# A change to a kernel

A Trainium2 kernel in raw Bass. Each change is traced through the code before it is run; then its result is given, and at the end why.

## The inputs

From the reference program:

~~~python
D_MODEL = 1024
BATCH = 1
SEQ = 256
DEPTH = 1
DEC_BATCH = 1
DEC_SEQ = 2048
PAST_LEN = 128
MIX_POOL = D_MODEL // 4
MIX_LRU = D_MODEL // 2
MIX_CONV = D_MODEL // 4
MIX_WIDTH = MIX_POOL + MIX_LRU + MIX_CONV
IN_COLS = MIX_POOL + 2 * MIX_LRU + 2 * MIX_CONV
POOL_WINDOWS = (2, 4, 8, 16)
POOL_GROUPS = len(POOL_WINDOWS)
POOL_GROUP_WIDTH = MIX_POOL // POOL_GROUPS
LRU_HEADS = 8
LRU_HEAD_DIM = MIX_LRU // LRU_HEADS
LRU_CONV_WIDTH = 4
RG_C = 8.0
CONV_WIDTH = 31
CONV_GROUPS = 4
N_EXPERTS = 16
CAPACITY_FACTOR = 2
D_FF_EXPERT = 11 * D_MODEL // 8
RMS_EPS = 1e-6
GN_EPS = 1e-5
kernel_name = 'hybrid_pool_rglru_conformer_ec_encoder'
~~~

The reference program's inputs, by name, type and shape:

~~~text
x_prompt: float32 [1, 256, 1024]
x_sample: float32 [1, 2048, 1024]
norm1_g: float32 [1, 1024]
w_in: float32 [1, 1024, 1792]
pool_w: float32 [1, 4, 64, 64]
pool_scale: float32 [1, 256]
lru_conv_w: float32 [1, 4, 512]
lru_conv_b: float32 [1, 512]
lru_wa: float32 [1, 2, 8, 64, 64]
lru_ba: float32 [1, 2, 512]
lru_wx: float32 [1, 2, 8, 64, 64]
lru_bx: float32 [1, 2, 512]
lru_lambda: float32 [1, 2, 512]
conv_dw_w: float32 [1, 31, 256]
conv_dw_b: float32 [1, 256]
conv_gn_g: float32 [1, 256]
conv_gn_b: float32 [1, 256]
conv_pw_w: float32 [1, 256, 256]
conv_pw_b: float32 [1, 256]
w_out: float32 [1, 1024, 1024]
norm2_g: float32 [1, 1024]
router_w: float32 [1, 1024, 16]
exp_w_gate: float32 [1, 16, 1024, 1408]
exp_w_up: float32 [1, 16, 1024, 1408]
exp_w_down: float32 [1, 16, 1408, 1024]
final_g: float32 [1024]
~~~

## The kernel

This version passes the check below. Parts that the changes do not touch are left out, as marked.

~~~python
from contextlib import ExitStack
import concourse.bass as bass
from concourse import mybir
F32 = mybir.dt.float32
F32R = mybir.dt.float32r
BF16 = mybir.dt.bfloat16
I32 = mybir.dt.int32
ALU = mybir.AluOpType
ACT = mybir.ActivationFunctionType
AX = mybir.AxisListType
P = 128
D = 1024
KD = D // P
SAMPLE, PROMPT = 2048, 256
T = SAMPLE + PROMPT
NT = T // P
ST = SAMPLE // P
PTL = PROMPT // P
E = 16
FF = 11 * D // 8
KF = FF // P
CAP_S = 2 * SAMPLE // E
CAP_P = 2 * PROMPT // E
SLOTS = CAP_S + CAP_P
PITCH = 320
BLK = 32
NB = SLOTS // BLK
NLRU = 4
RMS_EPS = 1e-6
GN_EPS = 1e-5
PAD = 16
ROW = PAD + SAMPLE + PAD + PROMPT + PAD
LO, HI = PAD, ROW - PAD
SEQ = [(PAD, SAMPLE), (PAD + SAMPLE + PAD, PROMPT)]
SEG = [(512 * s, PAD + 512 * s, 512) for s in range(SAMPLE // 512)] + [(SAMPLE, SEQ[1][0], PROMPT)]
NS = len(SEG)
C_IDENT, C_MEAN, C_TRI, C_ONES, C_SAME, C_IOTA = 0, 128, 256, 384, 512, 640
C_ID = 896
C_EDGE = C_ID + 2 * NT
C_INVW = C_EDGE + 32
C_CAP = C_INVW + 2
C_PART = C_CAP + 2 * E
C_N = C_PART + 2
V_DW = 0
V_DWB = V_DW + 62
V_GNG = V_DWB + 2
V_GNB = V_GNG + 2
V_PWB = V_GNB + 2
V_PSC = V_PWB + 2
V_LRU = V_PSC + 2
L_CW, L_CB, L_BA, L_BX, L_LAM, L_N = 0, 4, 5, 7, 9, 11
V_N = V_LRU + NLRU * L_N
RAW, SPLIT = 6, 5
AHEAD = SPLIT - 1
CHUNKS = 2 * KF + KD
PER_SLOT = CHUNKS // RAW
PARTS = P // CAP_P
QD = D // PARTS
LATE = 4 * (4 * NT * E + 2 * 2 * E + 4 * NT + 6 * P) + 2 * (6 * NT * E + 3 * P) + 768
GELU_K = 1.5957691216057308
def wait(eng, sem, value):
    if isinstance(value, int) and value <= 0:
        return
    eng.wait_ge(sem, value)
def apart(eng, passed):
    eng.sem_inc(passed, 1)
class Steps:
    def __init__(self, eng, sem):
        self.eng, self.sem, self.base, self.n = eng, sem, 0, 0
    def done(self, ins):
        ins.then_inc(self.sem, 1)
        self.n += 1
    def wait(self):
        self.eng.wait_ge(self.sem, self.base + self.n)
    def link(self, ins):
        self.done(ins)
        self.wait()
    def enter(self, i, per):
        self.start = self.base + self.n
        self.base, self.n, self.per = self.start + i * per, 0, per
    def leave(self, count):
        assert self.n == self.per, (self.n, self.per)
        self.base, self.n = self.start + count * self.per, 0
def encoder_layer(nc, x, consts, vecs, norm1_g, w_in, pool_w, lru_wa, lru_wx, conv_pw_w, w_out,
                  norm2_g, router_w, w_gate, w_up, w_down, final_g, y):
    ctx = ExitStack()
    with ctx:
        sem_of = lambda name: ctx.enter_context(nc.semaphore(name))
# ... lines 89 to 91 left out
            def __init__(self, at):
                self.at = at
            def take(self, name, shape, dt):
                size = 2 if dt == BF16 else 4
                for n in shape[1:]:
                    size *= n
                t = nc.alloc_sbuf_tensor_at(name, shape, dt, offset=self.at)
                self.at = -(-(self.at + size) // 32) * 32
                assert self.at <= limit, (name, self.at, limit)
                return t
        keep = Region(base)
        cst = keep.take("cst", [P, C_N], F32)
# ... lines 104 to 132 left out
        rows = lower.take("rows", [P, 12, ROW], F32)
# ... lines 134 to 200 left out
        ps = ctx.enter_context(nc.psum_tensor("ps", [P, 8, 512], F32))
        mixed = nc.dram_tensor("mixed", [D, T], F32, kind="Internal").ap()
        resid = nc.dram_tensor("resid", [T, D], F32, kind="Internal").ap()
        resid_parts = resid.rearrange("t (q n) -> (t q) n", n=QD)
        tokens = nc.dram_tensor("tokens", [T, D], F32, kind="Internal").ap()
        token_parts = tokens.rearrange("t (q n) -> (t q) n", n=QD)
        def turned(ap, first=0, count=KD):
            ap = ap.rearrange("p (q k i) -> p q k i", q=PARTS, k=KD)
            return ap[:, :, first:first + count, :].rearrange("p q k i -> p k q i")
        def straight(ap, count=KD):
            return ap.rearrange("p (k q i) -> p k q i", q=PARTS, k=count)
        def gain_of(v):
            return v.rearrange("(k q i) -> q k i", q=PARTS, k=KD)
# ... lines 214 to 221 left out
        act_step, dve_step, pool_step = sem_of("act_step"), sem_of("dve_step"), sem_of("pool_step")
# ... lines 223 to 226 left out
        rows_zeroed = sem_of("rows_zeroed")
        w_ld = [sem_of(f"w_ld{p}") for p in range(2)]
        seg_full, seg_out = sem_of("seg_full"), sem_of("seg_out")
# ... lines 230 to 234 left out
        pooled = sem_of("pooled")
# ... lines 236 to 267 left out
        PER_L = 6
        FIRST_W = [10, 12, 11, 13, 0, 1, 2, 6]
        FIRST_G = [G_A0, G_G0, G_A1, G_G1, G_P0, G_P1, G_U, G_GT]
        x_rows = lambda t: x[bass.ds(t * P, P), :]
        def wo_in(k):
            if k % 4 < 2:
                return w_ring[:, k % 4, :, :].rearrange("p k n -> p (k n)")
            return rows[:, 7, (k % 4 - 2) * D:(k % 4 - 1) * D]
        W_USED0 = SPLIT
        REL0 = PER_REL = KF + KD
        HH0 = 2
        def over_tiles(e, body, step=None, per=0):
            for t in range(2):
                body(t, t, 0)
            with e.Fori(0, NT // 2 - 2) as i:
                if step:
                    step.enter(i, per)
                for p in range(2):
                    body(2 * i + 2 + p, p, i + 1)
                if step:
                    step.leave(NT // 2 - 2)
            for t in range(NT - 2, NT):
                body(t, t % 2, t // 2)
        def ring_tiles(e, body, step=None, per=0):
            for t in range(2):
                body(t, t, 0)
            with e.Fori(0, (NT - 2) // 4) as i:
                if step:
                    step.enter(i, per)
                for q in range(4):
                    body(4 * i + q + 2, (q + 2) % 4, i + (q + 2) // 4)
                if step:
                    step.leave((NT - 2) // 4)
        block = ctx.enter_context(nc.Block())
        @block.sync
        def _(sp_eng):
            e = sp_eng
            w_tile = lambda c: w_in.rearrange("(k p) n -> p k n", p=P)[:, :, bass.ds(c * P, P)]
            def w_load(n, c):
                if n >= 2:
                    e.wait_ge(seg_full, NS * (FIRST_G[n - 2] + 1))
                e.dma_start(w_ring[:, n % 2, :, :], w_tile(c)).then_inc(w_ld[n % 2], 16)
            def n1_load(t, q):
                wait(e, n1_hr, t - 3)
                apart(e, passed)
                e.dma_start(n1_x[:, q, :], x_rows(t)).then_inc(n1_xld[q], 16)
            n1_load(0, 0)
            e.dma_start(gain_a[:], norm1_g.partition_broadcast(P)).then_inc(gain_a_ld, 16)
            e.dma_start(cst[:], consts).then_inc(cst_ld, 16)
            for t in range(1, 4):
                n1_load(t, t)
# ... lines 319 to 326 left out
            def bd_load(l):
                for d in range(2):
                    for h in range(2):
                        for g, src in ((0, lru_wa), (1, lru_wx)):
                            e.dma_start(bd_w[64 * h:64 * h + 64, 2 * d + g, 64 * h:64 * h + 64],
                                        src[d, bass.ds(2 * l + h, 1), :, :].rearrange("a i j -> i (a j)")
                                        ).then_inc(bdw_ld, 16)
# ... lines 334 to 342 left out
            def store_row(src, tile, s):
                for (c0, n), t0 in zip(SEQ, (0, SAMPLE)):
                    e.dma_start(mixed[bass.ds(tile * P, P), t0:t0 + n], rows[:, src, c0:c0 + n]
                                ).then_inc(mix_st[s], 16)
            e.wait_ge(seg_out, NS * (G_PM0 + 1))
            store_row(10, 0, 0)
            e.wait_ge(seg_out, NS * (G_PM1 + 1))
            store_row(11, 1, 1)
            e.wait_ge(seg_out, NS * (G_PW0 + 1))
            store_row(2, 6, 2)
            e.wait_ge(seg_out, NS * (G_PW1 + 1))
            store_row(4, 7, 3)
            with e.Fori(0, NLRU - 1) as l:
# ... lines 356 to 379 left out
            def s3_load(t, p):
                wait(e, mi_lo, t - 1)
                apart(e, passed)
                e.dma_start(mix_in[:, p, :, :], mix_v[:, :, bass.ds(t * P, P)]).then_inc(mi_ld[p], 16)
                wait(e, s3_sd, t - 1)
                apart(e, passed)
                e.dma_start(s3_x[:, p, :], x_rows(t)).then_inc(s3x_ld[p], 16)
            def resid_store(t, p):
                e.wait_ge(resid_r, 2 * t + 2)
                apart(e, passed)
                e.dma_start(resid[bass.ds(t * P, P), :], s3_r[:, p, :]).then_inc(resid_st[p], 16)
            def tokens_store(t, p):
                e.wait_ge(s3_hr, t + 1)
                apart(e, passed)
                e.dma_start(tokens[bass.ds(t * P, P), :], s3_h[:, p, :]).then_inc(tok_st[p], 16)
            def chunk_src(ex, n):
                if n < 2 * KF:
                    w = (w_gate, w_up)[n % 2][bass.ds(ex, 1), :, (n // 2) * P:(n // 2 + 1) * P]
                    return w.rearrange("a (k p) n -> p (a k) n", p=P)
                w = w_down[bass.ds(ex, 1), :, (n - 2 * KF) * P:(n - 2 * KF + 1) * P]
                return w.rearrange("a (k p) n -> p (a k) n", p=P)
            def chunk_load(ex, n):
                k = KD if n < 2 * KF else KF
                e.dma_start(raw[:, n % RAW, 0:k * P].rearrange("p (k n) -> p k n", k=k),
                            chunk_src(ex, n)).then_inc(raw_ld[n % RAW], 16)
# ... lines 405 to 428 left out
            with e.Fori(0, E - 1) as ex:
                for n in range(CHUNKS):
                    e.wait_ge(lo_done, CHUNKS * ex + n + 1)
                    apart(e, passed)
                    m = n + RAW
                    chunk_load(ex + m // CHUNKS, m % CHUNKS)
            for n in range(CHUNKS - RAW):
                e.wait_ge(lo_done, CHUNKS * (E - 1) + n + 1)
                chunk_load(E - 1, n + RAW)
            e.wait_ge(added, 16 * NB * E)
            def f_load(t, q):
                wait(e, f_y, t - 3)
                apart(e, passed)
                e.dma_start(fin_x[:, q, :], resid[bass.ds(t * P, P), :]).then_inc(fx_ld[q], 16)
            def f_store(t, p):
                e.wait_ge(f_y, t + 1)
                apart(e, passed)
                e.dma_start(y[bass.ds(t * P, P), :], fin_y[:, p, :]).then_inc(f_st[p], 16)
# ... lines 447 to 456 left out
                f_load(t + 4, t % 4)
            for t in range(NT - 4, NT):
                f_store(t, t % 2)
            for p in range(2):
                e.wait_ge(f_st[p], 16 * NT // 2)
                e.wait_ge(resid_st[p], 16 * NT // 2)
                e.wait_ge(tok_st[p], 16 * NT // 2)
        @block.gpsimd
        def _(pool):
            e = pool
            step = Steps(e, pool_step)
            e.memset(bd_w[:], 0.0).then_inc(bd_zeroed, 1)
            e.memset(bd_pool[:], 0.0).then_inc(bd_zeroed, 1)
            for c in (0, PAD + SAMPLE, ROW - PAD):
                e.memset(rows[:, 0:9, c:c + PAD], 0.0).then_inc(rows_zeroed, 1)
            e.wait_ge(n1_tr, NT)
            for c in (0, PAD + SAMPLE, ROW - PAD):
                e.memset(rows[:, 9:12, c:c + PAD], 0.0).then_inc(rows_zeroed, 1)
            half = slice(64, 128)
            Z, A, B = (10, 11), 6, 9
            for i in range(2):
                z = rows[:, Z[i], :]
                e.wait_ge(seg_out, NS * (G_P0 + i + 1))
                e.wait_ge(rows_zeroed, 6)
                a, b = rows[:, A, :], rows[:, B, :]
                step.link(e.tensor_tensor(a[:, 1:ROW], z[:, 0:ROW - 1], z[:, 1:ROW], ALU.add))
                if i == 0:
                    step.link(e.tensor_tensor(b[half, 2:ROW - 1], a[half, 1:ROW - 2],
                                              a[half, 3:ROW], ALU.add))
                else:
                    step.link(e.tensor_tensor(b[:, 2:ROW - 1], a[:, 1:ROW - 2], a[:, 3:ROW], ALU.add))
                    step.link(e.tensor_tensor(a[:, 4:ROW - 3], b[:, 2:ROW - 5], b[:, 6:ROW - 1], ALU.add))
                    step.link(e.tensor_tensor(b[half, 8:ROW - 7], a[half, 4:ROW - 11],
                                              a[half, 12:ROW - 3], ALU.add))
                step.link(e.tensor_copy(a[half, LO:HI], b[half, LO:HI]))
                for c0, n in SEQ:
                    for first, c in ((0, c0), (8, c0 + n - 8)):
                        edge = cst[:, C_EDGE + 16 * i + first:C_EDGE + 16 * i + first + 8]
                        step.done(e.tensor_tensor(a[:, c:c + 8], a[:, c:c + 8], edge, ALU.mult))
                step.wait()
                step.link(e.tensor_scalar(a[:, LO:HI], a[:, LO:HI], cst[:, C_INVW + i:C_INVW + i + 1],
                                          None, ALU.mult))
                e.tensor_tensor(z[:, LO:HI], a[:, LO:HI], z[:, LO:HI], ALU.subtract).then_inc(pooled, 1)
                e.wait_ge(pooled, i + 1)
            e.wait_ge(gn_out, 2)
            e.wait_ge(seg_full, NS * (G_PW1 + 1))
            e.memset(rows[:, 0:6, PAD + SAMPLE:PAD + SAMPLE + PAD], 0.0).then_inc(rows_zeroed, 1)
            mid = slice(LO, HI)
            with e.Fori(0, NLRU) as l:
                e.wait_ge(ge_arg, l + 1)
                e.tensor_tensor(rows[:, 6, mid], rows[:, 6, mid], rows[:, 8, mid], ALU.mult).then_inc(ge_out, 1)
                for d in range(2):
                    e.wait_ge(seg_out, NS * (G_LOOP + PER_L * l + 2 * d + 2))
                    it = rows[:, 1 + 3 * d, mid]
                    e.tensor_tensor(it, it, rows[:, 9, mid], ALU.mult).then_inc(lru_i, 1)
                e.wait_ge(ge_sig, l + 1)
                e.tensor_tensor(rows[:, 8, mid], rows[:, 8, mid], rows[:, 6, mid], ALU.mult).then_inc(ge_out, 1)
            def gather(nx):
                e.wait_ge(list_ready, nx + 1)
                if not (isinstance(nx, int) and nx == 0):
                    e.wait_ge(x_turned, 3 * nx)
                apart(e, passed)
                for c in range(NB):
                    e.indirect_dma_start(gathered[:, c, :], None, token_parts,
                                         bass.IndirectOffsetOnAxis(ap=idx_next[:, c:c + 1], axis=0)
                                         ).then_inc(x_got[c // 3], 16)
                for g in range(3):
                    e.wait_ge(x_got[g], 48 * nx + 48)
            def pool_expert(ex, last):
                e.tensor_copy(idx_cur[:], idx_next[:]).then_inc(list_moved, 1)
                e.tensor_copy(gate_cur[:], gate_next[:]).then_inc(list_moved, 1)
# ... lines 528 to 530 left out
                for c in range(NB):
                    e.wait_ge(y_out, NB * ex + c + 1)
                    apart(e, passed)
                    e.indirect_dma_start(resid_parts, bass.IndirectOffsetOnAxis(ap=idx_cur[:, c:c + 1], axis=0),
                                         y_rows[:, c, :], None, compute_op=ALU.add).then_inc(added, 16)
                e.wait_ge(added, 16 * NB * (ex + 1))
                e.sem_inc(rows_free, 1)
# ... lines 538 to 546 left out
        def _(act):
            e = act
            step = Steps(e, act_step)
            def rms(x_ap, junk, which, q, ready):
                one = slice(q, q + 1)
                step.link(e.activation(junk, x_ap, ACT.Square, accum_out=ssq[:, which, one]))
                e.activation(sdev[:, which, one], ssq[:, which, one], ACT.Sqrt, bias=RMS_EPS,
                             scale=1.0 / D).then_inc(ready, 1)
            def n1_evac(t, p):
                e.wait_ge(n1_tr, t + 1)
                apart(e, passed)
                e.activation(normT[:, 0:4, bass.ds(t * P, P)],
                             ps[:, 4 + 2 * p, :].rearrange("p (k n) -> p k n", n=P), ACT.Identity
                             ).then_inc(n1_eva, 1)
            def n1_tile(t, q, k):
                p = q % 2
                e.wait_ge(n1_xld[q], 16 * k + 16)
                rms(n1_x[:, q, :], n1_sq[:], 0, q, n1_sd)
                if not (isinstance(t, int) and t == 0):
                    n1_evac(t - 1, 1 - p)
# ... lines 567 to 573 left out
            def evac(g, row, func, between=(), **kw):
                for s, (t0, c0, n) in enumerate(SEG):
                    e.wait_ge(seg_full, NS * g + s + 1)
                    e.activation(rows[:, row, c0:c0 + n], ps[:, s, 0:n], func, **kw).then_inc(seg_out, 1)
                    for at, work in between:
                        if at == s:
                            work()
            V, C, S = (0, 3), (2, 4), (1, 5)
            def gn_square(i):
                for s, (t0, c0, n) in enumerate(SEG):
                    e.wait_ge(centred, NS * i + s + 1)
                    e.activation(rows[:, V[i], c0:c0 + n], rows[:, C[i], c0:c0 + n],
                                 ACT.Square).then_inc(squared, 1)
            def gn_scale(i):
                evac((G_VAR0, G_VAR1)[i], V[i], ACT.Ln, bias=GN_EPS)
                e.wait_ge(seg_out, NS * ((G_VAR0, G_VAR1)[i] + 1))
                e.activation(rows[:, V[i], LO:HI], rows[:, V[i], LO:HI], ACT.Exp, scale=-0.5
                             ).then_inc(gn_norm, 1)
            def gn_affine(i):
                g, b = vec[:, V_GNG + i:V_GNG + i + 1], vec[:, V_GNB + i:V_GNB + i + 1]
                e.wait_ge(gn_sil, i + 1)
                step.link(e.activation(rows[:, S[i], LO:HI], rows[:, C[i], LO:HI], ACT.Sigmoid,
                                       scale=g, bias=b))
                e.activation(rows[:, C[i], LO:HI], rows[:, C[i], LO:HI], ACT.Identity, scale=g, bias=b
                             ).then_inc(gn_aff, 1)
            def bd_high(l):
                e.wait_ge(bdw_ld, 16 * 8 * (l + 1))
                if not (isinstance(l, int) and l == 0):
                    e.wait_ge(seg_full, NS * (G_LOOP + PER_L * (l - 1) + 4))
                e.activation(bd_parts[:, 0, :, :], bd_w[:], ACT.Copy).then_inc(bd_hi, 1)
            def u_high(l):
                e.wait_ge(u_conv, l + 1)
                e.activation(u_parts[:, 0, LO:HI], rows[:, 9, LO:HI], ACT.Copy).then_inc(u_hi, 1)
            e.wait_ge(rows_zeroed, 3)
            evac(G_A0, 0, ACT.Identity)
            evac(G_G0, 1, ACT.Sigmoid)
# ... lines 610 to 630 left out
            for s in (2, 3):
                e.wait_ge(mix_st[s], 32)
            e.wait_ge(rows_zeroed, 7)
            e.wait_ge(sp_set, 2)
            def wo_high(*ks):
                for k in ks:
                    e.wait_ge(wo_ld[k % 4], 16 * (k // 4 + 1))
                    e.activation(wo_h[:, k, :], wo_in(k), ACT.Copy).then_inc(wo_hi, 1)
            def lru_tile(l, last):
                at = lambda n: vec_l[:, n:n + 1]
                spc = lambda k, d: sp_l[:, k - 5, d:d + 1]
# ... lines 642 to 644 left out
                def gate(d, k):
                    off = (L_BA, L_BX)[k]
                    for s, (t0, c0, n) in enumerate(SEG):
                        e.wait_ge(seg_full, NS * (g0 + 2 * d + k) + s + 1)
                        e.activation(rows[:, 3 * d + k, c0:c0 + n], ps[:, s, 0:n], ACT.Sigmoid,
                                     bias=at(off + d)).then_inc(seg_out, 1)
                gate(0, 0)
                gate(0, 1)
# ... lines 653 to 655 left out
                e.wait_ge(ge_out, 2 * l + 1)
                e.activation(rows[:, 6, LO:HI], rows[:, 6, LO:HI], ACT.Sigmoid).then_inc(ge_sig, 1)
                if last:
                    wo_high(2, 3)
                gate(1, 1)
                e.wait_ge(seg_out, NS * (g0 + 4))
                for d in range(2):
                    r, ex = rows[:, 3 * d, LO:HI], rows[:, 3 * d + 2, LO:HI]
# ... lines 664 to 682 left out
            def mix_hi(t, p, k):
                e.wait_ge(mi_ld[p], 16 * k + 16)
                wait(e, out_full, 2 * (t - 1))
                e.activation(mix_h[:, p, :, :], mix_in[:, p, :, :], ACT.Copy).then_inc(mi_hi, 1)
            def s3_evac(t, p):
                e.wait_ge(s3_tr, t + 1)
                wait(e, rt_full, t - 1)
                e.activation(s3_hT[:, p, 0:4, :], ps[:, 4, :].rearrange("p (k n) -> p k n", n=P),
                             ACT.Identity).then_inc(s3_eva, 1)
            def s3_tile(t, p, k):
                if not (isinstance(t, int) and t == NT - 1):
                    mix_hi(t + 1, 1 - p, k + p)
                if not (isinstance(t, int) and t == 0):
                    s3_evac(t - 1, 1 - p)
                e.wait_ge(resid_r, 2 * t + 2)
                rms(s3_r[:, p, :], s3_x[:, p, :], 1, p, s3_sd)
# ... lines 699 to 702 left out
            e.activation(aff[:], aff[:], ACT.Exp).then_inc(sm_exp, 1)
            def high(ex, m):
                e.wait_ge(raw_ld[m % RAW], 16 * (PER_SLOT * ex + m // RAW + 1))
                e.wait_ge(w_used, CHUNKS * ex + m + 1)
                k = KD if m % CHUNKS < 2 * KF else KF
                e.activation(w_h[:, m % SPLIT, 0:k * P], raw[:, m % RAW, 0:k * P], ACT.Copy
                             ).then_inc(hi_done, 1)
            def x_high(nx, g):
                e.wait_ge(x_turned, 3 * nx + 3)
                if not (isinstance(nx, int) and nx == 0):
                    e.wait_ge(w_used, W_USED0 + CHUNKS * (nx - 1) + 2 * KF)
                e.activation(x_h[:, 4 * g:4 * g + 4, 0:SLOTS], xT[:, 4 * g:4 * g + 4, :], ACT.Copy
                             ).then_inc(xh_done, 1)
            def scaled_rows(ex):
                e.wait_ge(rel, REL0 + PER_REL * (ex + 1))
                e.wait_ge(list_moved, 2 * ex + 2)
                for c in range(NB):
                    e.activation(y_rows[:, c, :], y_rows[:, c, :], ACT.Copy, scale=gate_cur[:, c:c + 1]
                                 ).then_inc(y_out, 1)
            def act_expert(ex, last):
                for n in range(CHUNKS):
                    if not (last and n + AHEAD >= CHUNKS):
                        high(ex, n + AHEAD)
                    if n < 2 * KF and n % 2 == 0:
                        j = n // 2
                        e.wait_ge(w_used, W_USED0 + CHUNKS * ex + n + 1)
                        e.wait_ge(rel, REL0 + PER_REL * ex + j - 1)
                        e.activation(sig[:, j % 2, :], ps[:, 2 * (j % 2), 0:SLOTS], ACT.Sigmoid
                                     ).then_inc(sig_done, 1)
                    if 2 <= n <= 2 * KF and n % 2 == 0:
                        j = n // 2 - 1
                        e.wait_ge(rel, REL0 + PER_REL * ex + j + 1)
                        e.activation(h_h[:, j, 0:SLOTS], hid[:, j % 2, :], ACT.Copy).then_inc(hh_done, 1)
                    if n in (2 * KF + 1, 2 * KF + 2) and not last:
                        x_high(ex + 1, n - 2 * KF - 1)
                scaled_rows(ex)
            e.wait_ge(out_full, 2 * NT)
            for m in range(AHEAD):
                high(0, m)
            for g in range(2):
                x_high(0, g)
            with e.Fori(0, E - 1) as ex:
                act_expert(ex, False)
            act_expert(E - 1, True)
            def f_tile(t, q, k):
                e.wait_ge(fx_ld[q], 16 * k + 16)
                rms(fin_x[:, q, :], fin_sq[:], 2, q, f_sd)
            ring_tiles(e, f_tile, step, 4)
        @block.tensor
        def _(pe):
            e = pe
            e.sem_inc(w_used, W_USED0)
            e.wait_ge(cst_ld, 16)
            def turn(bank, src, cols=(0, 4)):
                for k in range(*cols):
                    c = (k - cols[0]) * P
                    ins = e.transpose(ps[:, bank, c:c + P], src(k), ident)
                return ins
            def n1_tile(t, p, k):
                e.wait_ge(n1_hr, t + 1)
                wait(e, n1_eva, t - 1)
                wait(e, n1_evd, t - 1)
                src = lambda k: n1_h[:, p, k * P:(k + 1) * P]
                turn(4 + 2 * p, src, (0, 4))
                turn(5 + 2 * p, src, (4, 8)).then_inc(n1_tr, 1)
# ... lines 768 to 783 left out
            def segments(g, mats):
                for s, (t0, c0, n) in enumerate(SEG):
                    wait(e, seg_out, NS * (g - 1) + s + 1)
                    pairs = mats(s, t0, c0, n)
                    for m, (lhs, rhs) in enumerate(pairs):
                        ins = e.matmul(ps[:, s, 0:n], lhs, rhs, start=m == 0, stop=m == len(pairs) - 1)
                    ins.then_inc(seg_full, 1)
                return ins
            def z_tile(g, n_tile, between=(), done=0):
                slot = n_tile % 2 if isinstance(n_tile, int) else n_tile[1]
                for s, (t0, c0, n) in enumerate(SEG):
                    if s < done:
                        continue
                    wait(e, seg_out, NS * (g - 1) + s + 1)
                    for k in range(KD):
                        ins = e.matmul(ps[:, s, 0:n], w_ring[:, slot, k, :], normT[:, k, t0:t0 + n],
# ... lines 800 to 804 left out
            def z_first(g, n, between=()):
                e.wait_ge(w_ld[n % 2], 16 * (n // 2 + 1))
                z_tile(g, n, between)
            def mean_of(i, *segs):
                e.wait_ge(conv_done, i + 1)
                for s in segs:
                    t0, c0, n = SEG[s]
                    q = NS * i + s
                    wait(e, centred, q - 2)
                    e.matmul(ps[:, 5 + q % 3, 0:n], mean_w, rows[:, (2, 4)[i], c0:c0 + n],
                             start=True, stop=True).then_inc(mean_full, 1)
            def var_of(i):
                for s, (t0, c0, n) in enumerate(SEG):
                    wait(e, seg_out, NS * ((G_VAR0, G_VAR1)[i] - 1) + s + 1)
                    e.wait_ge(squared, NS * i + s + 1)
                    e.matmul(ps[:, s, 0:n], mean_w, rows[:, (0, 3)[i], c0:c0 + n],
                             start=True, stop=True).then_inc(seg_full, 1)
# ... lines 822 to 831 left out
            for i in range(2):
                e.wait_ge(pooled, i + 1)
                segments(G_PM0 + i, lambda s, t0, c0, n: [(bd_pool[:, i, :], rows[:, 10 + i, c0:c0 + n])])
            e.wait_ge(gn_out, 2)
            for j in range(2):
                segments(G_PW0 + j, lambda s, t0, c0, n: [
                    (pw_sb[:, i, j * P:(j + 1) * P], rows[:, (0, 3)[i], c0:c0 + n]) for i in range(2)])
            def lru_tile(l, last):
                e.wait_ge(bd_lo, l + 1)
                e.wait_ge(u_lo, l + 1)
# ... lines 842 to 854 left out
            def out_half(t, p, h):
                cols = slice(512 * h, 512 * h + 512)
                n = 0
                for k in range(KD):
                    for lhs, rhs in ((mix_l, wo_h), (mix_h, wo_l), (mix_h, wo_h)):
                        n += 1
                        ins = e.matmul(ps[:, 2 * p + h, :], lhs[:, p, k, :], rhs[:, k, cols],
                                       start=n == 1, stop=n == 3 * KD)
                ins.then_inc(out_full, 1)
            def s3_turn(t, p):
                e.wait_ge(s3_hr, t + 1)
                wait(e, s3_eva, t)
                wait(e, s3_evd, t)
                src = lambda k: s3_h[:, p, k * P:(k + 1) * P]
                turn(4, src, (0, 4))
                turn(5, src, (4, 8)).then_inc(s3_tr, 1)
            def s3_logits(t, p):
                e.wait_ge(s3_eva, t + 1)
                e.wait_ge(s3_evd, t + 1)
                wait(e, logit_r, t)
                for k in range(KD):
                    ins = e.matmul(ps[:, 6, 0:E], s3_hT[:, p, k, :], router[:, k, :],
                                   start=k == 0, stop=k == KD - 1)
                ins.then_inc(rt_full, 1)
            def s3_tile(t, p, k):
                first = isinstance(t, int) and t == 0
                e.wait_ge(mi_lo, t + 1)
                wait(e, resid_r, 2 * (t - 1))
                out_half(t, p, 0)
                if isinstance(t, int) and t == 1:
                    e.wait_ge(gain_b_ld, 16 * 36)
                if not first:
                    s3_turn(t - 1, 1 - p)
                out_half(t, p, 1)
                if not first:
                    s3_logits(t - 1, 1 - p)
# ... lines 891 to 895 left out
            def count(mask):
                for c, tiles in ((0, range(ST)), (E, range(ST, NT))):
                    for t in tiles:
                        ins = e.matmul(ps[:, 7, c:c + E], ones_bf[:], mask[:, t, :],
                                       start=t == tiles[0], stop=t == tiles[-1])
                return ins
# ... lines 902 to 915 left out
            def ranks(mask):
                e.matmul(ps[:, 6, 0:NT * E], tri_bf[:], mask[:].rearrange("p t e -> p (t e)"),
                         start=True, stop=False, skip_group_check=True)
                for first, end in ((0, ST), (ST, NT)):
                    for t in range(first, end - 1):
                        n = end - 1 - t
                        ins = e.matmul(ps[:, 6, (t + 1) * E:end * E].rearrange("p (t e) -> p t e", e=E),
                                       ones_bf[:], mask[:, t:t + 1, :].to_broadcast([P, n, E]),
                                       start=False, stop=True, skip_group_check=True)
                return ins
# ... lines 926 to 930 left out
            def slot_list(nx):
                e.wait_ge(oh_ready, 2 * nx + 2)
                wait(e, list_ready, nx)
                for c, tiles, n in ((0, range(ST), NB - 1), (NB - 1, range(ST, NT), 1)):
                    for t in tiles:
                        ins = e.matmul(ps[:, 4, 5 * c:5 * c + 5 * n], onehot[:, t, :],
                                       placed[:, t, 0:n, :].rearrange("p c n -> p (c n)"),
                                       start=t == tiles[0], stop=t == tiles[-1])
                ins.then_inc(list_mm, 1)
            def pe_expert(ex, last):
                for n in range(CHUNKS):
                    e.wait_ge(lo_done, CHUNKS * ex + n + 1)
                    slot = n % SPLIT
                    wh = lambda k: w_h[:, slot, k * P:(k + 1) * P]
                    wl = lambda k: w_l[:, slot, k * P:(k + 1) * P]
                    if n < 2 * KF:
# ... lines 947 to 950 left out
                        if n % 2 == 0:
                            e.wait_ge(rel, REL0 + PER_REL * ex + (j - 1 if j >= 2 else 2 * j - 2))
                        m = 0
                        for k in range(KD):
# ... lines 955 to 982 left out
        def _(dve):
# ... lines 984 to 988 left out
            def normed(out, x_ap, gain, which, q, before):
                one = slice(q, q + 1)
                step.link(e.reciprocal(rstd[:, which, one], sdev[:, which, one]))
                before()
                return e.scalar_tensor_tensor(out=out, in0=x_ap, scalar=rstd[:, which, one], in1=gain[:],
                                              op0=ALU.mult, op1=ALU.mult)
            def n1_evac(t, p):
                e.wait_ge(n1_tr, t + 1)
                e.tensor_copy(normT[:, 4:8, bass.ds(t * P, P)],
                              ps[:, 5 + 2 * p, :].rearrange("p (k n) -> p k n", n=P)).then_inc(n1_evd, 1)
            def n1_tile(t, q, k):
                p = q % 2
                e.wait_ge(n1_sd, t + 1)
                normed(n1_h[:, p, :], n1_x[:, q, :], gain_a, 0, q,
                       lambda: wait(e, n1_tr, t - 1)).then_inc(n1_hr, 1)
                if not (isinstance(t, int) and t == 0):
                    n1_evac(t - 1, 1 - p)
# ... lines 1006 to 1008 left out
            e.wait_ge(vec_ld, 16)
            e.tensor_copy(tri_bf[:], cst[:, C_TRI:C_TRI + P]).then_inc(bf_set, 1)
            e.tensor_copy(ones_bf[:], cst[:, C_ONES:C_ONES + P]).then_inc(bf_set, 1)
            e.tensor_copy(iota_bf[:], cst[:, C_IOTA:C_IOTA + BLK]).then_inc(bf_set, 1)
            e.tensor_copy(moving[:, :, 0:2], cst[:, C_ID:C_ID + 2 * NT].rearrange("p (t c) -> p t c", c=2)
                          ).then_inc(bf_set, 1)
            e.memset(list_sb[:], 0.0).then_inc(bf_set, 1)
            S = lambda k: sp[:, k, :, :]
# ... lines 1017 to 1029 left out
            step.link(e.scalar_tensor_tensor(out=S(7), in0=S(4), scalar=2.0, in1=S(7),
                                             op0=ALU.mult, op1=ALU.add))
            e.tensor_scalar(S(5), S(7), 4.0, None, ALU.mult).then_inc(sp_set, 1)
            e.tensor_scalar(S(6), S(7), -8.0, None, ALU.mult).then_inc(sp_set, 1)
            mid = slice(LO, HI)
            V, C, G = (0, 3), (2, 4), (1, 5)
            def centre(i, *segs):
                for s in segs:
                    t0, c0, n = SEG[s]
                    q = NS * i + s
                    e.wait_ge(mean_full, q + 1)
                    seg = rows[:, C[i], c0:c0 + n]
                    e.tensor_tensor(seg, seg, ps[:, 5 + q % 3, 0:n], ALU.subtract).then_inc(centred, 1)
            for i in range(2):
                e.wait_ge(seg_out, NS * (2 * i + 2))
                v, c = V[i], C[i]
                e.tensor_tensor(rows[:, v, mid], rows[:, v, mid], rows[:, 1, mid], ALU.mult).then_inc(glu, 1)
                e.wait_ge(glu, i + 1)
                tap = lambda k: vec[:, V_DW + 31 * i + k:V_DW + 31 * i + k + 1]
# ... lines 1049 to 1063 left out
            def lru_conv(l):
                at = lambda n: vec[:, bass.ds(V_LRU + l * L_N + n, 1)]
                u, c = rows[:, 7, :], rows[:, 9, mid]
                step.link(e.tensor_scalar(c, u[:, LO - 2:HI - 2], at(L_CW), at(L_CB), ALU.mult, ALU.add))
                for k in range(1, 4):
                    ins = e.scalar_tensor_tensor(out=c, in0=u[:, LO - 2 + k:HI - 2 + k], scalar=at(L_CW + k),
                                                 in1=c, op0=ALU.mult, op1=ALU.add)
                    if k < 3:
                        step.link(ins)
                    else:
                        ins.then_inc(u_conv, 1)
                e.wait_ge(bd_hi, l + 1)
                e.tensor_tensor(bd_parts[:, 1, :, :], bd_w[:], bd_parts[:, 0, :, :].bitcast(F32), ALU.subtract
                                ).then_inc(bd_lo, 1)
                e.wait_ge(u_hi, l + 1)
                e.tensor_tensor(u_parts[:, 1, mid], c, u_parts[:, 0, mid].bitcast(F32), ALU.subtract
                                ).then_inc(u_lo, 1)
            def gn_mult(i):
                e.wait_ge(gn_norm, i + 1)
                e.wait_ge(centred, NS * (i + 1))
                e.tensor_tensor(rows[:, C[i], mid], rows[:, C[i], mid], rows[:, V[i], mid], ALU.mult
                                ).then_inc(gn_sil, 1)
            def gn_silu(i):
                e.wait_ge(gn_aff, i + 1)
                e.tensor_tensor(rows[:, V[i], mid], rows[:, C[i], mid], rows[:, G[i], mid], ALU.mult
                                ).then_inc(gn_out, 1)
            gn_mult(0)
            centre(1, 0, 1, 2, 3, 4)
            gn_silu(0)
            gn_mult(1)
            gn_silu(1)
            e.wait_ge(seg_out, NS * (G_U + 1))
            e.wait_ge(pooled, 2)
            lru_conv(0)
            def wo_low(*ks):
                for k in ks:
                    e.wait_ge(wo_hi, k + 1)
                    e.tensor_tensor(wo_l[:, k, :], wo_in(k), wo_h[:, k, :].bitcast(F32), ALU.subtract
                                    ).then_inc(wo_lo, 1)
            def lru_tile(l, last):
                e.wait_ge(seg_out, NS * (G_LOOP + PER_L * l))
                step.link(e.tensor_tensor(rows[:, 6, mid], rows[:, 8, mid], rows[:, 8, mid], ALU.mult))
                e.tensor_scalar(rows[:, 6, mid], rows[:, 6, mid], GELU_K * 0.044715, GELU_K, ALU.mult, ALU.add
                                ).then_inc(ge_arg, 1)
                if last:
                    wo_low(0, 1, 2, 3)
                for d in range(2):
                    r, ex = rows[:, 3 * d, mid], rows[:, 3 * d + 2, mid]
                    e.wait_ge(gate_t, 2 * l + d + 1)
                    step.link(e.scalar_tensor_tensor(out=r, in0=ex, scalar=1.0, in1=r, op0=ALU.add, op1=ALU.mult))
                    step.done(e.tensor_scalar(ex, r, -1.0, 1.0, ALU.mult, ALU.add))
                    e.scalar_tensor_tensor(out=r, in0=r, scalar=-2.0, in1=r, op0=ALU.add, op1=ALU.mult
                                           ).then_inc(lru_nb, 1)
# ... lines 1117 to 1132 left out
                if not last:
                    e.wait_ge(seg_out, NS * (G_LOOP + PER_L * l + 5))
                    e.wait_ge(seg_full, NS * (G_LOOP + PER_L * l + 4))
                    e.wait_ge(lru_i, 2 * l + 2)
# ... lines 1137 to 1143 left out
            def mix_low(t, p):
                e.wait_ge(mi_hi, t + 1)
                e.tensor_tensor(mix_l[:, p, :, :], mix_in[:, p, :, :], mix_h[:, p, :, :].bitcast(F32),
                                ALU.subtract).then_inc(mi_lo, 1)
            def s3_evac(t, p):
                e.wait_ge(s3_tr, t + 1)
                wait(e, rt_full, t - 1)
                e.tensor_copy(s3_hT[:, p, 4:8, :], ps[:, 5, :].rearrange("p (k n) -> p k n", n=P)
                              ).then_inc(s3_evd, 1)
            def s3_logits(t):
                e.wait_ge(rt_full, t + 1)
                e.tensor_copy(aff[:, bass.ds(t, 1), :].rearrange("p a e -> p (a e)"), ps[:, 6, 0:E]
                              ).then_inc(logit_r, 1)
# ... lines 1157 to 1170 left out
                def free():
                    wait(e, tok_st[p], 16 * k)
                    wait(e, s3_tr, t - 1)
# ... lines 1174 to 1183 left out
            step.link(e.tensor_reduce(smax[:, 0, :], aff[:], AX.X, ALU.max))
            e.tensor_tensor(aff[:], aff[:], spread(smax[:, 0, :], E), ALU.subtract).then_inc(sm_max, 1)
            e.wait_ge(sm_exp, 1)
            step.link(e.tensor_reduce(smax[:, 0, :], aff[:], AX.X, ALU.add))
# ... lines 1188 to 1231 left out
            def compare(out, op, ready, lim):
                for tiles, cols, n in groups:
                    lims = lim[:, cols].unsqueeze(1).to_broadcast([P, n, E])
                    e.tensor_tensor(out[:, tiles, :], aff[:, tiles, :], lims, op).then_inc(ready, 1)
# ... lines 1236 to 1238 left out
            compare(same, ALU.is_equal, rk_in, lim)
            def low(ex, m):
                e.wait_ge(hi_done, CHUNKS * ex + m + 1)
                k = KD if m % CHUNKS < 2 * KF else KF
                e.tensor_tensor(w_l[:, m % SPLIT, 0:k * P], raw[:, m % RAW, 0:k * P],
                                w_h[:, m % SPLIT, 0:k * P].bitcast(F32), ALU.subtract).then_inc(lo_done, 1)
            low(0, 0)
            low(0, 1)
# ... lines 1247 to 1263 left out
            def one_hots(nx):
                wait(e, list_mm, nx)
                step.done(e.tensor_copy(pos_hi[:].unsqueeze(2), slot_hi[:, :, bass.ds(nx, 1)]))
                step.done(e.tensor_copy(pos_lo[:].unsqueeze(2), slot_lo[:, :, bass.ds(nx, 1)]))
                step.done(e.tensor_copy(moving[:, :, 2:5].unsqueeze(2), gate_parts[:, :, bass.ds(nx, 1), :]))
                step.wait()
                step.link(e.tensor_tensor(slot_row[:], iota_bf[:, 0:NB - 1].unsqueeze(1).to_broadcast([P, NT, NB - 1]),
                                          pos_hi[:].unsqueeze(2).to_broadcast([P, NT, NB - 1]), ALU.is_equal))
                wide = [P, NT, NB - 1, 5]
                e.tensor_tensor(placed[:], slot_row[:].unsqueeze(3).to_broadcast(wide),
                                moving[:].unsqueeze(2).to_broadcast(wide), ALU.mult).then_inc(oh_ready, 1)
                wide = [P, NT, PARTS, BLK]
                e.tensor_tensor(onehot[:].rearrange("p t (r n) -> p t r n", n=BLK),
                                iota_bf[:].unsqueeze(1).unsqueeze(1).to_broadcast(wide),
                                pos_lo[:].unsqueeze(2).unsqueeze(3).to_broadcast(wide),
                                ALU.is_equal).then_inc(oh_ready, 1)
            def read_list(nx):
                e.wait_ge(list_mm, nx + 1)
                wait(e, list_moved, 2 * nx)
                step.link(e.tensor_copy(list_sb[:], ps[:, 4, 0:5 * NB].rearrange("p (c n) -> p c n", n=5)))
                step.done(e.scalar_tensor_tensor(out=list_tok[:], in0=list_sb[:, :, 0], scalar=float(P),
                                                 in1=list_sb[:, :, 1], op0=ALU.mult, op1=ALU.add))
                step.link(e.tensor_tensor(list_tmp[:], list_sb[:, :, 2], list_sb[:, :, 3], ALU.add))
                step.link(e.scalar_tensor_tensor(out=idx_next[:], in0=list_tok[:], scalar=float(PARTS),
                                                 in1=cst[:, C_PART:C_PART + 1].to_broadcast([P, NB]),
                                                 op0=ALU.mult, op1=ALU.add))
                e.tensor_tensor(gate_next[:], list_tmp[:], list_sb[:, :, 4], ALU.add).then_inc(list_ready, 1)
            def x_turn(nx, g):
                e.wait_ge(x_got[g], 48 * nx + 48)
                e.transpose(xT[:, :, 3 * BLK * g:3 * BLK * g + 3 * BLK].rearrange("p k (c n) -> p c k n", n=BLK),
                            gathered[:, 3 * g:3 * g + 3, :].rearrange("p c (k i) -> p c k i", i=BLK)
                            ).then_inc(x_turned, 1)
            def x_low(nx, g):
                ks = slice(4 * g, 4 * g + 4)
                e.wait_ge(xh_done, 2 * nx + g + 1)
                e.tensor_tensor(x_l[:, ks, 0:SLOTS], xT[:, ks, :], x_h[:, ks, 0:SLOTS].bitcast(F32),
                                ALU.subtract).then_inc(xl_done, 1)
            def dve_expert(ex, last):
                for n in range(CHUNKS):
                    if not (last and n + AHEAD >= CHUNKS):
                        low(ex, n + AHEAD)
                    if 2 <= n <= 2 * KF and n % 2 == 0:
                        j = n // 2 - 1
                        e.wait_ge(hh_done, HH0 + KF * ex + j + 1)
                        e.tensor_tensor(h_l[:, j, 0:SLOTS], hid[:, j % 2, :], h_h[:, j, 0:SLOTS].bitcast(F32),
                                        ALU.subtract).then_inc(hl_done, 1)
                    if n < 2 * KF and n % 2 == 1:
                        j = n // 2
                        g, u = ps[:, 2 * (j % 2), 0:SLOTS], ps[:, 2 * (j % 2) + 1, 0:SLOTS]
                        e.wait_ge(sig_done, KF * ex + j + 1)
                        step.link(e.tensor_tensor(sig[:, j % 2, :], g, sig[:, j % 2, :], ALU.mult))
                        e.wait_ge(w_used, W_USED0 + CHUNKS * ex + n + 1)
                        e.wait_ge(hh_done, HH0 + KF * ex + j - 1)
                        e.tensor_tensor(hid[:, j % 2, :], u, sig[:, j % 2, :], ALU.mult).then_inc(rel, 1)
                    if n == 4 and not last:
                        one_hots(ex + 1)
                    if n == 10 and not last:
                        read_list(ex + 1)
                    if 2 * KF - 3 <= n < 2 * KF and not last:
                        x_turn(ex + 1, n - 2 * KF + 3)
                    if n in (2 * KF + 2, 2 * KF + 3) and not last:
                        x_low(ex + 1, n - 2 * KF - 2)
                    if n >= 2 * KF:
                        dd = n - 2 * KF
                        e.wait_ge(w_used, W_USED0 + CHUNKS * ex + n + 1)
                        if dd == 0:
                            e.wait_ge(rows_free, ex + 1)
                        e.transpose(y_rows[:, :, BLK * dd:BLK * dd + BLK],
                                    ps[:, 2 + dd % 2, 0:SLOTS].rearrange("p (c n) -> p c n", n=BLK)
                                    ).then_inc(rel, 1)
            for p in range(2):
                e.wait_ge(tok_st[p], 16 * NT // 2)
                e.wait_ge(resid_st[p], 16 * NT // 2)
            one_hots(0)
            read_list(0)
            low(0, 3)
            for g in range(3):
                x_turn(0, g)
            for g in range(2):
                x_low(0, g)
# ... lines 1344 to 1387 left out
    for half in range(2):
        c[:, C_PART + half] = p // CAP_P + PARTS * half
    return c
def kernel(**inputs):
# ... lines 1392 to 1415 left out
    args = [nc.dram_tensor(k, w.shape, mybir.dt.from_np(w.dtype), kind="ExternalInput").ap()
            for k, w in arrays.items()]
    args.append(nc.dram_tensor("y", (T, D), F32, kind="ExternalOutput").ap())
# ... lines 1419 to 1423 left out
~~~

## The check

Each version is built for the chip and then run in the instruction-level simulator with its race detector on. The run must end, and the outputs must be finite and agree with the reference within bounds. A version can fail by a data race, a semaphore race, a deadlock, NaN or inf, wrong values, a read of memory that it has not written, or a refusal by the build. The simulator fills memory that was never written with NaN and refuses most reads of bytes that still belong to an earlier tile. The race detector takes semaphore waits and drains, with what follows from them, as order. Queue order serves between TensorE's matmuls and transposes, except in the row-tile case below; on another engine it does not order a compute instruction's write after an earlier compute instruction's read, whatever the distance. It also counts as data races, when nothing orders them, two engines on one PSUM bank and 32-partition quadrant, reads included; two matmuls from different row tiles of one tiling mode into one bank and quadrant; and two Pool instructions in which different Q7 cores both read or both write the same 16 partitions, the cores being counted from each operand's start partition. A wait on an engine's compute instruction covers its earlier compute instructions. Most reads of SBUF or PSUM bytes last written under another tensor's name are refused, padding included.

## Change 1, to the kernel above

~~~diff
--- before.py
+++ after.py
@@ -472,32 +472,6 @@
             e.wait_ge(n1_tr, NT)
             for c in (0, PAD + SAMPLE, ROW - PAD):
                 e.memset(rows[:, 9:12, c:c + PAD], 0.0).then_inc(rows_zeroed, 1)
-            half = slice(64, 128)
-            Z, A, B = (10, 11), 6, 9
-            for i in range(2):
-                z = rows[:, Z[i], :]
-                e.wait_ge(seg_out, NS * (G_P0 + i + 1))
-                e.wait_ge(rows_zeroed, 6)
-                a, b = rows[:, A, :], rows[:, B, :]
-                step.link(e.tensor_tensor(a[:, 1:ROW], z[:, 0:ROW - 1], z[:, 1:ROW], ALU.add))
-                if i == 0:
-                    step.link(e.tensor_tensor(b[half, 2:ROW - 1], a[half, 1:ROW - 2],
-                                              a[half, 3:ROW], ALU.add))
-                else:
-                    step.link(e.tensor_tensor(b[:, 2:ROW - 1], a[:, 1:ROW - 2], a[:, 3:ROW], ALU.add))
-                    step.link(e.tensor_tensor(a[:, 4:ROW - 3], b[:, 2:ROW - 5], b[:, 6:ROW - 1], ALU.add))
-                    step.link(e.tensor_tensor(b[half, 8:ROW - 7], a[half, 4:ROW - 11],
-                                              a[half, 12:ROW - 3], ALU.add))
-                step.link(e.tensor_copy(a[half, LO:HI], b[half, LO:HI]))
-                for c0, n in SEQ:
-                    for first, c in ((0, c0), (8, c0 + n - 8)):
-                        edge = cst[:, C_EDGE + 16 * i + first:C_EDGE + 16 * i + first + 8]
-                        step.done(e.tensor_tensor(a[:, c:c + 8], a[:, c:c + 8], edge, ALU.mult))
-                step.wait()
-                step.link(e.tensor_scalar(a[:, LO:HI], a[:, LO:HI], cst[:, C_INVW + i:C_INVW + i + 1],
-                                          None, ALU.mult))
-                e.tensor_tensor(z[:, LO:HI], a[:, LO:HI], z[:, LO:HI], ALU.subtract).then_inc(pooled, 1)
-                e.wait_ge(pooled, i + 1)
             e.wait_ge(gn_out, 2)
             e.wait_ge(seg_full, NS * (G_PW1 + 1))
             e.memset(rows[:, 0:6, PAD + SAMPLE:PAD + SAMPLE + PAD], 0.0).then_inc(rows_zeroed, 1)
@@ -721,7 +695,8 @@
                                  ).then_inc(y_out, 1)
             def act_expert(ex, last):
                 for n in range(CHUNKS):
-                    if not (last and n + AHEAD >= CHUNKS):
+                    ahead = not (last and n + AHEAD >= CHUNKS)
+                    if ahead and n != 2 * KF:
                         high(ex, n + AHEAD)
                     if n < 2 * KF and n % 2 == 0:
                         j = n // 2
@@ -733,6 +708,8 @@
                         j = n // 2 - 1
                         e.wait_ge(rel, REL0 + PER_REL * ex + j + 1)
                         e.activation(h_h[:, j, 0:SLOTS], hid[:, j % 2, :], ACT.Copy).then_inc(hh_done, 1)
+                    if ahead and n == 2 * KF:
+                        high(ex, n + AHEAD)
                     if n in (2 * KF + 1, 2 * KF + 2) and not last:
                         x_high(ex + 1, n - 2 * KF - 1)
                 scaled_rows(ex)
@@ -1087,13 +1064,37 @@
                 e.wait_ge(gn_aff, i + 1)
                 e.tensor_tensor(rows[:, V[i], mid], rows[:, C[i], mid], rows[:, G[i], mid], ALU.mult
                                 ).then_inc(gn_out, 1)
+            def pool_mix(i):
+                half = slice(64, 128)
+                z, a, b = rows[:, 10 + i, :], rows[:, 6, :], rows[:, 9, :]
+                e.wait_ge(seg_out, NS * (G_P0 + i + 1))
+                e.wait_ge(rows_zeroed, 6)
+                step.link(e.tensor_tensor(a[:, 1:ROW], z[:, 0:ROW - 1], z[:, 1:ROW], ALU.add))
+                if i == 0:
+                    step.link(e.tensor_tensor(b[half, 2:ROW - 1], a[half, 1:ROW - 2],
+                                              a[half, 3:ROW], ALU.add))
+                else:
+                    step.link(e.tensor_tensor(b[:, 2:ROW - 1], a[:, 1:ROW - 2], a[:, 3:ROW], ALU.add))
+                    step.link(e.tensor_tensor(a[:, 4:ROW - 3], b[:, 2:ROW - 5], b[:, 6:ROW - 1], ALU.add))
+                    step.link(e.tensor_tensor(b[half, 8:ROW - 7], a[half, 4:ROW - 11],
+                                              a[half, 12:ROW - 3], ALU.add))
+                step.link(e.tensor_copy(a[half, LO:HI], b[half, LO:HI]))
+                for c0, n in SEQ:
+                    for first, c in ((0, c0), (8, c0 + n - 8)):
+                        edge = cst[:, C_EDGE + 16 * i + first:C_EDGE + 16 * i + first + 8]
+                        step.done(e.tensor_tensor(a[:, c:c + 8], a[:, c:c + 8], edge, ALU.mult))
+                step.wait()
+                e.scalar_tensor_tensor(out=z[:, mid], in0=a[:, mid], scalar=cst[:, C_INVW + i:C_INVW + i + 1],
+                                       in1=z[:, mid], op0=ALU.mult, op1=ALU.subtract).then_inc(pooled, 1)
+                e.wait_ge(pooled, i + 1)
             gn_mult(0)
             centre(1, 0, 1, 2, 3, 4)
             gn_silu(0)
+            pool_mix(0)
+            pool_mix(1)
             gn_mult(1)
             gn_silu(1)
             e.wait_ge(seg_out, NS * (G_U + 1))
-            e.wait_ge(pooled, 2)
             lru_conv(0)
             def wo_low(*ks):
                 for k in ks:
@@ -1300,13 +1301,16 @@
                                 ALU.subtract).then_inc(xl_done, 1)
             def dve_expert(ex, last):
                 for n in range(CHUNKS):
-                    if not (last and n + AHEAD >= CHUNKS):
+                    ahead = not (last and n + AHEAD >= CHUNKS)
+                    if ahead and n != 2 * KF:
                         low(ex, n + AHEAD)
                     if 2 <= n <= 2 * KF and n % 2 == 0:
                         j = n // 2 - 1
                         e.wait_ge(hh_done, HH0 + KF * ex + j + 1)
                         e.tensor_tensor(h_l[:, j, 0:SLOTS], hid[:, j % 2, :], h_h[:, j, 0:SLOTS].bitcast(F32),
                                         ALU.subtract).then_inc(hl_done, 1)
+                    if ahead and n == 2 * KF:
+                        low(ex, n + AHEAD)
                     if n < 2 * KF and n % 2 == 1:
                         j = n // 2
                         g, u = ps[:, 2 * (j % 2), 0:SLOTS], ps[:, 2 * (j % 2) + 1, 0:SLOTS]
@@ -1319,8 +1323,8 @@
                         one_hots(ex + 1)
                     if n == 10 and not last:
                         read_list(ex + 1)
-                    if 2 * KF - 3 <= n < 2 * KF and not last:
-                        x_turn(ex + 1, n - 2 * KF + 3)
+                    if 2 * KF - 5 <= n < 2 * KF - 2 and not last:
+                        x_turn(ex + 1, n - 2 * KF + 5)
                     if n in (2 * KF + 2, 2 * KF + 3) and not last:
                         x_low(ex + 1, n - 2 * KF - 2)
                     if n >= 2 * KF:
~~~

### Trace

1. Hunks in diff order.
- Pool loses the pooling loop: `rows` 10/11 (z), 6 (a), 9 (b), its `step` links, the waits on `seg_out`, `rows_zeroed` 6 and `pooled`, and the `pooled` increments.
- ACT, two hunks: at n = 2*KF, `high(ex, n + AHEAD)` moves behind the `h_h` copy (`w_h`, `hi_done`, `hh_done`).
- DVE gains `pool_mix`, called twice between `gn_silu(0)` and `gn_mult(1)`. The tensor_scalar and the subtract become one scalar_tensor_tensor. `e.wait_ge(pooled, 2)` is dropped before `lru_conv(0)`.
- DVE: at n = 2*KF, `low` moves behind `h_l` (`w_l`, `lo_done`, `hl_done`).
- DVE: `x_turn` moves from n = 2*KF-3.. to n = 2*KF-5.. (`gathered`, `xT`, `x_got`, `x_turned`).

2. Waits that left Pool. `rows_zeroed` 6 ordered the six memsets before Pool's later work. Can the seventh memset, `rows[:, 0:6, gap]`, now race with the first set over `rows[:, 0:9, gap]`? Pool still runs `e.wait_ge(gn_out, 2)`. The second `gn_out` comes from DVE's `gn_silu(1)`, which follows `pool_mix(0)`'s `rows_zeroed` 6 wait. The chain memset, DVE, `gn_out` 2, Pool orders them. It also orders Pool's later read of row 8's gap, which Pool zeroed itself. Waits at 3 and 6 remain distinct from the seventh increment. All the increments are Pool's own.

3. Pool's first later use of row 6 waits `ge_arg, l + 1`, which DVE increments in `lru_tile` after `pool_mix` and after linking its own row 6 write. Row 9 is read by Pool only after `seg_out` of the gate groups, which follow `u_lo`, PE and ACT. Neither relied on the removed loop.

4. `pool_mix` bytes. ROW = 16+2048+16+256+16 = 2352. z is written whole: columns 16..2063 and 2080..2335 by the evacuations, the three pads by the memsets of rows 9:12. The waits `seg_out, NS * (G_P0 + i + 1)` and `rows_zeroed, 6` cover both. a is written on 1..2351. b[2:2351] reads a[1:2350] and a[3:2352], each 2349 wide. For i = 1, a[4:2349] reads b[2:2347] and b[6:2351], 2345 each. b[half, 8:2345] reads a[4:2341] and a[12:2349], 2337 each. The copy of 16:2336 lies inside both. No unwritten element is read; `cst` is loaded, since `seg_out` follows PE's `cst_ld` wait.

5. Same-engine order on DVE. The Trainium skill (VectorE) says the DRAIN does not make a read-after-write safe, and the check does not order a write after an earlier read. Each dependent operation is a `step.link`. The four edge products touch columns 16..23, 2056..2063, 2080..2087 and 2328..2335, which are disjoint, and `step.wait()` follows. The fused operation reads a and z and writes z in place at the same elements. `pool_mix(1)` then overwrites a, which that fused operation reads: `e.wait_ge(pooled, i + 1)` stands between. b was last read by the linked tensor_copy, so `lru_conv(0)` may write row 9, and the dropped `pooled` 2 wait is contained in `pool_mix(1)`.

6. Arithmetic and legality. Before: a*invw, then that minus z. Now: op0 mult by `cst[:, C_INVW + i]`, op1 subtract `z`, so a*invw - z with the same sign. The scalar is a [128,1] fp32 SBUF operand. Half operands start at partition 64 in all inputs and outputs, and full ones at 0, so no operation has two SBUF inputs in different quadrants and the hang clause of the Trainium skill's VectorE page has no first party.

7. Rows 6 and 9 while DVE holds them. Could another engine or earlier DVE code be using them? Pool formerly wrote them from `seg_out` of P0 onward, alongside the convolution, so a concurrent user would need its own order. Printed users are `lru_conv` (row 9), `lru_tile` and Pool's loop (row 6), all later. Rows 9:12 await `n1_tr, NT` before zeroing, and DVE follows that zeroing. Hidden lines 1049 to 1063 are not visible; printed GN code names rows 0 to 5.

8. Could the new DVE order close a cycle? `pool_mix(1)` waits for evacuation of G_P1. The things it now delays are `gn_sil` 2 and `gn_out` 2. ACT's `gn_affine(1)` waits `gn_sil` 2; if ACT evacuated P1 after that, DVE and ACT would block. The order is in lines 610 to 630, left out. FIRST_G gives A0, G0, A1, G1, P0, P1, U, GT. On PE, the loop waiting on `pooled` comes before `e.wait_ge(gn_out, 2)`, so PE's next work wants pooling first, which agrees with the new order. The evacuation of P1 into row 11 reads no GN result. Nothing printed places P1 after `gn_affine(1)`.

9. PE consumers. `e.wait_ge(pooled, i + 1)` precedes PM0/PM1, and the increment is on the final write of z. ACT's evacuation back to row 10 follows PE through `seg_full`. `pooled` has one incrementing engine and two ordered increments.

10. ACT/DVE at n = 22, with KF = 11, CHUNKS = 30, AHEAD = 4. ACT first waits `rel` >= 19 + 19ex + 11. DVE gave that at n = 21 after `w_used` of chunk 21, and chunk 21 needed `lo_done` 30ex+22, given by `low(21)` at n = 17. So `h_h[10]` proceeds without chunk 26. Then `high(26)` waits `w_used` 30ex+27 = 5+30ex+22, which is chunk 21 used, the prior owner of slot 26%5 = 1. DVE then waits `hh_done` 2+11ex+11 for `h_l[10]`, and after it `low(26)` waits `hi_done` 30ex+27. Both engines keep the same order, so there is no cross wait. `high(25)` at n = 21 and `high(27)` at n = 23 keep the count sequence.

11. PE at chunks 22 to 25 needs `lo_done` 23 to 26, made at n = 18 to 21, so it does not need the moved pair. Chunk 26 waits `lo_done` 27. For the last expert, 22+4 = 26 < 30, so the call is kept. Trips ex = 0 and 14 have the same offsets, and no `step` count changes inside the expert body.

12. `x_turn` at n = 17, 18, 19. The list is read at n = 10 and raises `list_ready`; Pool's gather waits that and `x_turned, 3 * nx`, then raises `x_got[g]` by 48. Does the gather need anything from DVE after n = 16? Printed `gather` does not. Its call site is left out, but it cannot follow the adds of `ex`, which need `y_out` after n = 29, or n = 19 would already have blocked. `xT` was last read by `x_high` and `x_low` at n = 23..25 of the previous expert. `x_low` waits `xh_done`, and its own read is behind `xl_done` to PE to `w_used`, provided PE waits `xl_done` (lines 947 to 950 are left out); DVE takes many `w_used` waits before n = 17. `x_high` still needs `x_turned` 3nx+3, so an earlier turn only helps.

13. Weighing. No printed line yields a fault. The riskiest new access is DVE's overwrite of rows 6 and 9 in `pool_mix`, closed by `e.wait_ge(rows_zeroed, 6)`, the links and `e.wait_ge(pooled, i + 1)`. The residual risk is a deadlock through ACT's unseen order of P1 against `gn_affine(1)`. The forecast is a pass.

Verdict before the run: it passes the check (chance of passing: 89 in 100).

### Result

The version passed the check. It also gave the right result on a Trainium2 chip.

## Why change 1 passed

A near version failed with a data race:

~~~text
RaceCondition: Single-core race (core 0)
WRITE(rows_75) without proper synchronization with prior op READ(rows_75) which is DVE instruction #160, but this WRITE is only synchronized with DVE instructions through #159.
[cut]
~~~

From that version to this one:

~~~diff
--- before.py
+++ after.py
@@ -1087,4 +1087,5 @@
                 e.scalar_tensor_tensor(out=z[:, mid], in0=a[:, mid], scalar=cst[:, C_INVW + i:C_INVW + i + 1],
                                        in1=z[:, mid], op0=ALU.mult, op1=ALU.subtract).then_inc(pooled, 1)
+                e.wait_ge(pooled, i + 1)
             gn_mult(0)
             centre(1, 0, 1, 2, 3, 4)
@@ -1092,5 +1093,4 @@
             pool_mix(0)
             pool_mix(1)
-            e.wait_ge(pooled, 2)
             gn_mult(1)
             gn_silu(1)
~~~

`pool_mix` runs twice on DVE over the same scratch rows. The closing scalar_tensor_tensor of `pool_mix(0)` reads `a`, row 6. The first tensor_tensor of `pool_mix(1)` overwrites `a[:, 1:ROW]`. The waits at its head, on `seg_out` and on `rows_zeroed` 6, cover other engines' work and say nothing of that DVE read. The last `step.wait()` covers only the edge products before it. What orders the pair is `e.wait_ge(pooled, i + 1)` at the end of each call.

The near version had one `e.wait_ge(pooled, 2)` after both calls, too late for the reuse of row 6. Its message fits: a write to `rows` with a prior DVE read, #160, and synchronization only through #159. Likely #160 is the fused read of row 6, #159 the last edge product, and the write the first add of `pool_mix(1)`.

The deciding rule comes from the check and is confirmed by the message: outside TensorE, queue order does not order a compute instruction's write after an earlier compute instruction's read. The VectorE page measures stale reads after writes, not this direction. The old Pool loop carried the same wait inside its body.

The removed `e.wait_ge(pooled, 2)` before `lru_conv(0)` is replaced by the wait inside `pool_mix(1)`.

The trace in hindsight. The forecast was right. Step 5 decided it: it names the overwrite of `a` by `pool_mix(1)` against the fused read and closes it with `e.wait_ge(pooled, i + 1)`, the pair the near version's message likely reports.

Step 7's list of printed users is short: ACT's `u_high` and Pool's loop also read row 9, both later. Recounted: 22 + 4 = 26, `w_used` 30ex + 27 less the initial 5 is 30ex + 22, and `x_turn` runs at n = 17, 18, 19.

Steps 7, 8 and 12 rested on left-out lines. The pass settles, for the simulator, that ACT's unseen order of the P1 evacuation closes no cycle, that no race over rows 6 and 9 was reported, and that turning earlier is ordered against the readers of `xT`. The chip run gave the right result.

To carry over. When a helper that reuses scratch rows moves to VectorE and is called twice in a row, check that a completion wait stands between the last read of the scratch in one call and its first write in the next; a single wait after both calls does not order that pair for the race detector.
